# Head of the trunk kernel: token chunks regrouped from four to three, start-up interleave rewritten, rescale sum moved to GpSimd

A Trainium2 kernel in Tile, reviewed for correctness before it was run.

## The reference

~~~python
import math
import jax, jax.numpy as jnp
from jax import lax
import numpy as np
D_MODEL = 1024
BATCH = 1
SEQ = 1024
DEPTH = 1
DEC_BATCH = 8
DEC_SEQ = 8
PAST_LEN = 8192
PAGE_SIZE = 128
N_MEM = 256
D_A = 384
D_B = 384
N_XHEADS = 4
XHEAD_DIM = 64
D_X = N_XHEADS * XHEAD_DIM
D_MIX = D_A + D_B + D_X
CONV_A = 3
CONV_B = 31
SPLIT_SIZES = (D_A, D_A, D_A, D_A, D_B, D_B, D_B, D_X, D_X)
D_IN = 4 * D_A + 3 * D_B + 2 * D_X
EPS = 1e-6
kernel_name = "hybrid_shortconv_conformer_memxattn_step"
def rmsnorm(x, g):
    xf = x.astype(jnp.float32)
    out = xf * lax.rsqrt(jnp.mean(xf * xf, axis=-1, keepdims=True) + EPS)
    return (out * g.astype(jnp.float32)).astype(x.dtype)
def layernorm(x, g, b):
    xf = x.astype(jnp.float32)
    mu = jnp.mean(xf, axis=-1, keepdims=True)
    xc = xf - mu
    out = xc * lax.rsqrt(jnp.mean(xc * xc, axis=-1, keepdims=True) + EPS)
    return (out * g.astype(jnp.float32) + b.astype(jnp.float32)).astype(x.dtype)
def causal_dwconv(ctx, x, w, b):
    k = w.shape[0]
    xp = jnp.concatenate([ctx, x], axis=1)
    y = lax.conv_general_dilated(
        xp, w[:, None, :].astype(xp.dtype), window_strides=(1,), padding='VALID',
        dimension_numbers=('NWC', 'WIO', 'NWC'), feature_group_count=x.shape[-1])
    return y + b, xp[:, xp.shape[1] - (k - 1):]
def mem_kv(mem, g_mem, w_mk, w_mv):
    m = rmsnorm(mem, g_mem)
    bsz = mem.shape[0]
    k = (m @ w_mk).reshape(bsz, N_MEM, N_XHEADS, XHEAD_DIM)
    v = (m @ w_mv).reshape(bsz, N_MEM, N_XHEADS, XHEAD_DIM)
    return k, v
def cross_attn(q, k, v):
    scores = jnp.einsum('bshd,bmhd->bhsm', q, k).astype(jnp.float32) * (XHEAD_DIM ** -0.5)
    p = jax.nn.softmax(scores, axis=-1).astype(v.dtype)
    out = jnp.einsum('bhsm,bmhd->bshd', p, v)
    return out.reshape(q.shape[0], q.shape[1], D_X)
def mixer_layer(x, ctx_a, ctx_b, mk, mv, g_norm, w_in, w_conv_a, b_conv_a,
                w_conv_b, b_conv_b, ln_g, ln_b, w_out):
    bsz, slen, _ = x.shape
    h = rmsnorm(x, g_norm)
    proj = h @ w_in
    parts = []
    off = 0
    for sz in SPLIT_SIZES:
        parts.append(proj[..., off:off + sz])
        off += sz
    bg_a, cg_a, v_a, z_a, a_b, g_b, z_b, q_x, z_x = parts
    conv_a, new_ctx_a = causal_dwconv(ctx_a, cg_a * v_a, w_conv_a, b_conv_a)
    out_a = bg_a * conv_a * jax.nn.silu(z_a)
    u_b = a_b * jax.nn.sigmoid(g_b)
    conv_b, new_ctx_b = causal_dwconv(ctx_b, u_b, w_conv_b, b_conv_b)
    out_b = jax.nn.silu(layernorm(conv_b, ln_g, ln_b)) * jax.nn.silu(z_b)
    q = q_x.reshape(bsz, slen, N_XHEADS, XHEAD_DIM)
    out_x = cross_attn(q, mk, mv) * jax.nn.silu(z_x)
    mixed = jnp.concatenate([out_a, out_b, out_x], axis=-1)
    return x + mixed @ w_out, new_ctx_a, new_ctx_b
def setup_inputs(seed: int = 0) -> dict:
    key = jax.random.key(seed)
    ks = jax.random.split(key, 24)
    f32 = jnp.float32
    nrm = lambda k, shape, s: jax.random.normal(k, shape, f32) * s
    return {
        "x_prompt": nrm(ks[0], (BATCH, SEQ, D_MODEL), 1.0),
        "x_sample": nrm(ks[1], (DEC_BATCH, DEC_SEQ, D_MODEL), 1.0),
        "state_conv_a": nrm(ks[2], (DEPTH, DEC_BATCH, CONV_A - 1, D_A), 1.0),
        "state_conv_b": nrm(ks[3], (DEPTH, DEC_BATCH, CONV_B - 1, D_B), 0.5),
        "cache_mem_k": nrm(ks[4], (DEPTH, DEC_BATCH, N_MEM, N_XHEADS, XHEAD_DIM), 1.0),
        "cache_mem_v": nrm(ks[5], (DEPTH, DEC_BATCH, N_MEM, N_XHEADS, XHEAD_DIM), 1.0),
        "mem_prompt": nrm(ks[6], (BATCH, N_MEM, D_MODEL), 1.0),
        "g_norm": 1.0 + nrm(ks[7], (DEPTH, D_MODEL), 0.02),
        "w_in": nrm(ks[8], (DEPTH, D_MODEL, D_IN), D_MODEL ** -0.5),
        "w_conv_a": nrm(ks[9], (DEPTH, CONV_A, D_A), CONV_A ** -0.5),
        "b_conv_a": nrm(ks[10], (DEPTH, D_A), 0.01),
        "w_conv_b": nrm(ks[11], (DEPTH, CONV_B, D_B), CONV_B ** -0.5),
        "b_conv_b": nrm(ks[12], (DEPTH, D_B), 0.01),
        "ln_g": 1.0 + nrm(ks[13], (DEPTH, D_B), 0.02),
        "ln_b": nrm(ks[14], (DEPTH, D_B), 0.01),
        "w_out": nrm(ks[15], (DEPTH, D_MIX, D_MODEL), D_MIX ** -0.5),
        "g_mem": 1.0 + nrm(ks[16], (DEPTH, D_MODEL), 0.02),
        "w_mem_k": nrm(ks[17], (DEPTH, D_MODEL, D_X), D_MODEL ** -0.5),
        "w_mem_v": nrm(ks[18], (DEPTH, D_MODEL, D_X), D_MODEL ** -0.5),
        "g_final": 1.0 + nrm(ks[19], (D_MODEL,), 0.02),
    }
def reference(x_prompt, x_sample, state_conv_a, state_conv_b, cache_mem_k, cache_mem_v,
              mem_prompt, g_norm, w_in, w_conv_a, b_conv_a, w_conv_b, b_conv_b,
              ln_g, ln_b, w_out, g_mem, w_mem_k, w_mem_v, g_final):
    yp, ys = x_prompt, x_sample
    bsz = x_prompt.shape[0]
    pa_list, pb_list, pk_list, pv_list, sa_list, sb_list = [], [], [], [], [], []
    for l in range(DEPTH):
        params = (g_norm[l], w_in[l], w_conv_a[l], b_conv_a[l], w_conv_b[l], b_conv_b[l],
                  ln_g[l], ln_b[l], w_out[l])
        mk_p, mv_p = mem_kv(mem_prompt, g_mem[l], w_mem_k[l], w_mem_v[l])
        ctx0_a = jnp.zeros((bsz, CONV_A - 1, D_A), yp.dtype)
        ctx0_b = jnp.zeros((bsz, CONV_B - 1, D_B), yp.dtype)
        yp, pa, pb = mixer_layer(yp, ctx0_a, ctx0_b, mk_p, mv_p, *params)
        ys, sa, sb = mixer_layer(ys, state_conv_a[l], state_conv_b[l],
                                 cache_mem_k[l], cache_mem_v[l], *params)
        pa_list.append(pa); pb_list.append(pb); pk_list.append(mk_p); pv_list.append(mv_p)
        sa_list.append(sa); sb_list.append(sb)
    y_prompt = rmsnorm(yp, g_final)
    y_sample = rmsnorm(ys, g_final)
    return (y_prompt, y_sample,
            jnp.stack(pa_list), jnp.stack(pb_list), jnp.stack(pk_list), jnp.stack(pv_list),
            jnp.stack(sa_list), jnp.stack(sb_list))
_first_inputs = setup_inputs
def setup_inputs(seed=0):
    import zlib
    import numpy as np
    out = dict(_first_inputs(seed))
    spreads = {}
    factors = {'b_conv_a': 109.007,
     'b_conv_b': 8.0,
     'ln_g': 81.419,
     'ln_b': 154.649,
     'g_mem': 23.548,
     'g_final': 22.63,
     'cache_mem_k': 5.137,
     'cache_mem_v': 4.243,
     'state_conv_a': 2.947}
    for name, (base, spread) in spreads.items():
        noise = np.random.default_rng([zlib.crc32(name.encode()), seed]).standard_normal(out[name].shape)
        drawn = base * np.exp(spread * noise) if base else spread * noise
        out[name] = __import__('jax').numpy.asarray(drawn.astype(out[name].dtype))
    for name, factor in factors.items():
        out[name] = (out[name] * factor).astype(out[name].dtype)
    return out
_narrow_inputs = setup_inputs
def setup_inputs(seed=0):
    out = dict(_narrow_inputs(seed))
    wider = {'state_conv_a': 3.38, 'b_conv_a': 3.37, 'ln_g': 3.38, 'ln_b': 3.39, 'g_final': 3.18}
    for name, times in wider.items():
        mean = out[name].mean()
        out[name] = (mean + times * (out[name] - mean)).astype(out[name].dtype)
    return out
_drawn_inputs = setup_inputs
def setup_inputs(seed=0):
    import zlib
    import numpy as np
    out = dict(_drawn_inputs(seed))
    spreads = {}
    factors = {}
    for name, (base, spread) in spreads.items():
        noise = np.random.default_rng([zlib.crc32(name.encode()), seed]).standard_normal(out[name].shape)
        drawn = base * np.exp(spread * noise) if base else spread * noise
        out[name] = __import__('jax').numpy.asarray(drawn.astype(out[name].dtype))
    for name, factor in factors.items():
        out[name] = (out[name] * factor).astype(out[name].dtype)
    return out
~~~

## The kernel before

This version passed the check below.

Parts that the change does not touch are left out, as marked.

~~~python
from collections import deque
from contextlib import ExitStack
import concourse.bass as bass
import concourse.tile as tile
from concourse import mybir
from concourse._compat import with_exitstack
from concourse.masks import make_identity
F32 = mybir.dt.float32
F32R = mybir.dt.float32r
AF = mybir.ActivationFunctionType
ALU = mybir.AluOpType
AX = mybir.AxisListType
D = 1024
KT = 8
SEQ = 1024
NB = 8
NS = 64
NT = SEQ + NS
NMEM = 256
EPS = 1e-6
SCALE = 0.125
NBIG = 45
A0, A1, A2, A3, A4, A5 = 2, 9, 5, 3, 3, 1
S0, S1, S2, S3 = 4, 3, 2, 2
L0, L1, L2 = 1, 3, 2
T1, T2 = 2, 2
TAPPRI = 100
WARM = 9
HEAD = [(0, 256), (256, 256), (512, 256), (768, 320)]
REST = [(0, 384), (384, 384), (768, 320)]
NHEAD = 4
RAW = 512
@with_exitstack
def hybrid_trunk_kernel(
    ctx: ExitStack,
    tc: tile.TileContext,
    x_prompt, x_sample, state_conv_a, state_conv_b, cache_mem_k, cache_mem_v, mem_prompt,
    g_norm, w_in, w_conv_a, b_conv_a, w_conv_b, b_conv_b, ln_g, ln_b, w_out, g_mem,
    w_mem_k, w_mem_v, g_final,
    y_prompt, y_sample, nca_p, ncb_p, nmk, nmv, nca_s, ncb_s,
):
    nc = tc.nc
    S, G, T = nc.scalar, nc.gpsimd, nc.tensor
    last_v = [None]
    class Vector:
        def __getattr__(self, op):
            f = getattr(nc.vector, op)
            def call(*a, **k):
                r = f(*a, **k)
                last_v[0] = r.ins
                return r
            return call
    V = Vector()
    cst = ctx.enter_context(tc.tile_pool(name="cst", bufs=1))
    sml = ctx.enter_context(tc.tile_pool(name="sml", bufs=3))
    big = ctx.enter_context(tc.tile_pool(name="big", bufs=NBIG))
    mmp = ctx.enter_context(tc.tile_pool(name="mmp", bufs=4, space=bass.MemoryType.PSUM))
    sdp = ctx.enter_context(tc.tile_pool(name="sdp", bufs=4, space=bass.MemoryType.PSUM))
    uid = [0]
    def nm(s):
        uid[0] += 1
        return f"{s}_{uid[0]}"
    def B(s, dt=F32, cols=NT):
        return big.tile([128, cols], dt, tag="b", name=nm(s))
    def SD():
        return sdp.tile([128, 512], F32, tag="s", name=nm("sd"))
    def MM():
        return mmp.tile([128, 512], F32, tag="m", name=nm("mm"))
    def SM(s, cols):
        return sml.tile([128, cols], F32, tag=f"{s}{cols}", name=nm(s))
    pe_t, dve_t = [0.0], [0.0]
    steps, taps = deque(), deque()
    def mm(out, lhsT, rhs, start, stop, cost):
        T.matmul(out, lhsT, rhs, start=start, stop=stop)
        pe_t[0] += cost
    def mm3(out, lhs, rhs, n, first, last):
        mm(out, lhs[0], rhs[0], first, last, max(n / 2.4, 107))
    def tr(out, in_, n):
        T.transpose(out, in_, ident[:n, :n])
        pe_t[0] += 107
    def dv(ns):
        dve_t[0] += ns
    def run_taps(n):
        if not taps:
            return
        anchor = last_v[0]
        with tc.issue_after(anchor), tc.high_priority(offset=-TAPPRI):
            for _ in range(min(n, len(taps))):
                taps.popleft()()
    def taps_per(n):
        return 3 if n < NHEAD else T1 if n < 11 else T2
    def side():
        if steps:
# ... lines 94 to 96 left out
    def mk(f, *a):
        return lambda: f(*a)
    def flush_steps():
        while steps:
            side()
    epst = cst.tile([128, 1], F32, name="epst")
    warm = cst.tile([128, 1], F32, name="warm")
    ident = cst.tile([128, 128], F32, name="ident")
    graw = cst.tile([8, 128], F32, name="graw")
    gT = cst.tile([128, 16], F32, name="gT")
    prm = [cst.tile([128, 54], F32, name=f"prm{j}") for j in range(3)]
    u_s = [cst.tile([128, 334], F32, name=f"us{j}") for j in range(3)]
    s_s = [cst.tile([128, 82], F32, name=f"ss{j}") for j in range(3)]
    qblk = cst.tile([128, 2, NB, 32], F32, name="qblk")
    gf = [None]
    def rstd_chain(ss, n, mean_n, rows=128):
        y = SM("y", n)
        S.activation(y[:rows], ss, AF.Sqrt, bias=epst[:rows], scale=1.0 / mean_n)
        v = SM("v", n)
        V.tensor_scalar(v[:rows], ss, 1.0 / mean_n, EPS, ALU.mult, ALU.add)
        y0 = SM("y0", n)
        V.reciprocal(y0[:rows], y[:rows])
        t = SM("t", n)
        V.tensor_tensor(t[:rows], y0[:rows], v[:rows], ALU.mult)
        t2 = SM("t2", n)
        V.tensor_tensor(t2[:rows], t[:rows], y0[:rows], ALU.mult)
        t3 = SM("t3", n)
        V.tensor_scalar(t3[:rows], t2[:rows], -0.5, 1.5, ALU.mult, ALU.add)
        dv(800)
        return y0, t3
    hh = [None] * KT
    hl = [None] * KT
    xt = [None] * 9
    xrows = [128] * 8 + [64]
    xcols = [i * 128 for i in range(9)]
    groups = [[0, 1], [2, 3], [4, 5], [6, 7, 8]]
    def x_src(i):
        return x_prompt[0, i * 128:(i + 1) * 128, :] if i < 8 else x_sample.rearrange("b t d -> (b t) d")
    def x_load(i):
        xt[i] = xt[i] or B("x", cols=D)
        if xrows[i] < 128:
            G.memset(xt[i][xrows[i]:], 0.0)
        nc.sync.dma_start(xt[i][:xrows[i]], x_src(i))
    class Norm:
        def __init__(self, ts, rows):
            self.ts, self.rows, self.n = ts, rows, len(ts)
            self.ss = SM("ss", self.n)
            if min(rows) < 128:
                G.memset(self.ss, 1.0)
        def square(self, i):
            r = self.rows[i]
            junk = B("junk", cols=D)
            S.activation(junk[:r], self.ts[i][:r], AF.Square, accum_out=self.ss[:r, i:i + 1])
        def square_v(self, i):
            junk = B("junk", cols=D)
            V.tensor_tensor_reduce(
                junk, self.ts[i], self.ts[i], 1.0, 0.0, ALU.mult, ALU.add, self.ss[:, i:i + 1]
            )
            dv(1130)
        def chain(self):
            self.y0, self.t3 = rstd_chain(self.ss, self.n, D)
        def factor(self):
            self.f = SM("f", self.n)
            V.tensor_tensor(self.f, self.y0, self.t3, ALU.mult)
        def scale_act(self, i):
            r, t = self.rows[i], self.ts[i]
            S.activation(t[:r], t[:r], AF.Copy, scale=self.f[:r, i:i + 1])
        def scale(self, i, eng=None):
            r, t = self.rows[i], self.ts[i]
            (eng or V).tensor_scalar(t[:r], t[:r], self.y0[:r, i:i + 1], self.t3[:r, i:i + 1], ALU.mult, ALU.mult)
            if eng is None:
                dv(660)
    def x_half(i, h, q):
        if h == 0:
            xt[i] = B("x", cols=D)
        q.dma_start(xt[i][:, h * 512:h * 512 + 512], x_src(i)[:, h * 512:h * 512 + 512])
    def rescale(k):
        a, b = hh[k][:, :RAW], hl[k][:, :RAW]
        t = B("t", cols=RAW)
        V.tensor_tensor(t, a.bitcast(F32), b.bitcast(F32), ALU.add)
        V.tensor_tensor(t, t, rrow[0][:, RAW:], ALU.mult)
        S.copy(a, t)
        V.tensor_sub(b, t, a.bitcast(F32))
        dv(1900)
    def gm_T():
        ps = SD()
        T.transpose(ps[:, 0:8], graw, ident[:8, :8])
        V.tensor_copy(gT[:, 8:16], ps[:, 0:8])
    def x_T(c, k):
        x_ev(c, k, x_tr(c, k))
    def x_tr(c, k):
        off, n = HEAD[c]
        ps = SD()
        for i in groups[c]:
            o = xcols[i] - off
            tr(ps[:, o:o + 128], xt[i][:, k * 128:(k + 1) * 128], 128)
        return ps
    def x_ev(c, k, ps):
        x_ev_hi(c, k, ps)
        x_ev_lo(c, k, ps)
    def x_ev_hi(c, k, ps):
        off, n = HEAD[c]
        S.activation(hh[k][:, off:off + n], ps[:, :n], AF.Copy, scale=gT[:, k:k + 1])
    def x_ev_lo(c, k, ps):
        off, n = HEAD[c]
        V.scalar_tensor_tensor(
            hl[k][:, off:off + n], ps[:, :n], gT[:, k:k + 1],
            hh[k][:, off:off + n].bitcast(F32), ALU.mult, ALU.subtract,
        )
        dv(n / 0.96 + 130)
# ... lines 207 to 215 left out
    NCT = len(order)
    raw, whi, wlo = {}, {}, {}
    hrw, hwh, hwl = [None] * 4, [None] * 4, [None] * 4
    def hsl(k):
        return slice((k % 2) * 512, (k % 2) * 512 + 512)
    def hw_load(k, q=nc.sync):
        if k % 2 == 0:
            hrw[k // 2] = B("wr", cols=D)
        c0 = order[0][2] * 128
        q.dma_start(hrw[k // 2][:, hsl(k)], w_in[0, k * 128:(k + 1) * 128, c0:c0 + 512])
    def hw_hi(k, copy):
        if k % 2 == 0:
            hwh[k // 2] = B("wh", F32R, D)
            hwl[k // 2] = B("wl", F32R, D)
        copy(hwh[k // 2][:, hsl(k)], hrw[k // 2][:, hsl(k)])
    def hw_lo(k):
        V.tensor_sub(hwl[k // 2][:, hsl(k)], hrw[k // 2][:, hsl(k)], hwh[k // 2][:, hsl(k)].bitcast(F32))
        dv(602)
    def w_block(n, k, lo):
        if n < NHEAD:
            o = (k % 2) * 512 + n * 128
            return (hwl if lo else hwh)[k // 2][:, o:o + 128]
        return (wlo if lo else whi)[n][:, k * 128:(k + 1) * 128]
    def w_load(n):
        if n >= NCT:
            return
        c0 = order[n][2] * 128
        raw[n] = B("wr", cols=D)
        nc.sync.dma_start(
            raw[n].rearrange("p (k c) -> p k c", k=KT),
            w_in[0, :, c0:c0 + 128].rearrange("(k p) c -> p k c", p=128),
        )
    def split(dst_hi, dst_lo, src, a, b):
        S.copy(dst_hi[:, a:b], src[:, a:b])
        V.tensor_sub(dst_lo[:, a:b], src[:, a:b], dst_hi[:, a:b].bitcast(F32))
        dv((b - a) / 0.96 + 69)
    def w_hi(n, copy):
        whi[n] = B("wh", F32R, D)
        wlo[n] = B("wl", F32R, D)
        for a in (0, 512):
            copy(whi[n][:, a:a + 512], raw[n][:, a:a + 512])
    def w_lo(n):
        for a in (0, 512):
            V.tensor_sub(wlo[n][:, a:a + 512], raw[n][:, a:a + 512], whi[n][:, a:a + 512].bitcast(F32))
            dv(602)
    def w_split(n, half):
        if n >= NCT:
            return
        if half == 0:
            whi[n] = B("wh", F32R, D)
# ... lines 266 to 270 left out
    def tb(ap):
        return ap.rearrange("p (b t) -> p t b", b=NB)
    def queue_taps(j):
        w = prm[j][:, W31:W31 + 31]
        def tap(k):
            if k == 0:
                accB[j] = B("accB")
            acc = accB[j][:, :SEQ]
            src = u_p[j][:, k:k + SEQ]
            if k == 0:
                V.tensor_scalar(acc, src, w[:, 0:1], prm[j][:, BB:BB + 1], ALU.mult, ALU.add)
            else:
                V.scalar_tensor_tensor(acc, src, w[:, k:k + 1], acc, ALU.mult, ALU.add)
            dv(1200)
        reds = []
        def products(k0, nk):
            pr = B("prod", cols=D)
            p3 = pr[:, :nk * NS].rearrange("p (k i) -> p k i", i=NS)
            for k in range(nk):
                src = u_s[j][:, (k0 + k) * NB:(k0 + k) * NB + NS]
                S.activation(p3[:, k, :], src, AF.Copy, scale=w[:, k0 + k:k0 + k + 1])
            r = sml.tile([128, NS], F32, tag="red", name=nm("red"), bufs=2)
            V.reduce_sum(r, pr[:, :nk * NS].rearrange("p (k i) -> p i k", i=NS), axis=AX.X)
            dv(1000)
            reds.append(r)
        def total():
            V.scalar_tensor_tensor(
                tb(accB[j][:, SEQ:]), reds[0].rearrange("p (t b) -> p t b", b=NB), prm[j][:, BB:BB + 1],
                reds[1].rearrange("p (t b) -> p t b", b=NB), ALU.add, ALU.add,
            )
            dv(200)
        for k in range(31):
            taps.append(mk(tap, k))
            if k == 10:
                taps.append(mk(products, 0, 16))
            if k == 20:
                taps.append(mk(products, 16, 15))
        taps.append(total)
    sig = [None] * 3
    s_p = [None] * 3
    cgt = [None]
    tA = [None] * 3
    Q = [None] * 4
    aO = [None] * 2
    mh, ml = [None] * KT, [None] * KT
    ms = [None]
    def chunks(n):
        return HEAD if n < NHEAD else REST
    def pieces(ch):
        off, n = ch
        np_ = min(off + n, SEQ) - off
        return off, n, np_, n - np_
    rawc, rrow = [False], [None]
    def take(dst, ps, off, n):
        if rawc[0]:
            V.tensor_tensor(dst, ps[:, :n], rrow[0][:, RAW + off:RAW + off + n], ALU.mult)
            dv(n / 0.96 + 70)
        else:
            S.copy(dst, ps[:, :n])
    def us_new(j):
        return u_s[j][:, 240:304].rearrange("p (t b) -> p t b", b=NB)
    def ev_a(c, ps, j):
        off, n, p, s = pieces(c)
        if c[0] == 0:
            u_p[j] = B("u")
            G.memset(u_p[j][:, 0:30], 0.0)
        take(u_p[j][:, 30 + off:30 + off + p], ps, off, p)
        if s:
            S.copy(us_new(j), tb(ps[:, p:n]))
    def ev_g(c, ps, j):
        off, n, p, s = pieces(c)
        if c[0] == 0:
            sig[j] = B("sig")
        if j == 0:
            take(sig[j][:, off:off + n], ps, off, n)
            if s:
                S.activation(sig[0], sig[0], AF.Sigmoid)
                V.tensor_tensor(u_p[0][:, 30:30 + SEQ], u_p[0][:, 30:30 + SEQ], sig[0][:, :SEQ], ALU.mult)
                dv(1140)
        else:
            S.activation(sig[j][:, off:off + n], ps[:, :n], AF.Sigmoid)
            u = u_p[j][:, 30 + off:30 + off + p]
# ... lines 353 to 359 left out
    def ev_q(c, ps, j):
# ... lines 361 to 365 left out
        for i, (q, a, b) in enumerate(qs):
            S.copy(q[a, off:off + p], ps[a, :p])
            if s:
                h = 2 * j + i
                S.copy(qblk[a, j, :, h * 8:h * 8 + 8], ps[a, p:n].rearrange("p (b t) -> p b t", b=NB))
        for q, a, b in qs:
            V.tensor_sub(q[b, off:off + p], ps[a, :p], q[a, off:off + p].bitcast(F32))
# ... lines 373 to 392 left out
    def conv_a(j):
        if True:
# ... lines 395 to 398 left out
            def ssl(k):
                return s_s[j][:, k * NB:k * NB + NS].rearrange("p (t b) -> p t b", b=NB)
            V.tensor_scalar(o, s_p[j][:, 0:SEQ], ws[0], b, ALU.mult, ALU.add)
            V.tensor_scalar(os_, ssl(0), ws[0], b, ALU.mult, ALU.add)
            for k in (1, 2):
                V.scalar_tensor_tensor(o, s_p[j][:, k:k + SEQ], ws[k], o, ALU.mult, ALU.add)
                V.scalar_tensor_tensor(os_, ssl(k), ws[k], os_, ALU.mult, ALU.add)
            dv(4000)
    def ev_bg(c, ps, j):
# ... lines 408 to 411 left out
    def ev_z(c, ps, kk, src):
# ... lines 413 to 419 left out
        V.tensor_tensor(m, sz[0][:, off:off + n], m, ALU.mult)
        S.copy(mh[kk][:, off:off + p], m[:, :p])
        V.tensor_sub(ml[kk][:, off:off + p], m[:, :p], mh[kk][:, off:off + p].bitcast(F32))
        dv(2 * n / 0.96 + 140)
        if s:
            hi = ms[0][:, kk * 128:kk * 128 + 64]
            lo = ms[0][:, kk * 128 + 64:kk * 128 + 128]
            S.copy(hi, m[:, p:n])
            V.tensor_sub(lo, m[:, p:n], hi.bitcast(F32))
            dv(140)
    def evac(n, c, ps):
        kind, j, _ = order[n]
        c = chunks(n)[c]
        rawc[0] = n < NHEAD and c[0] < RAW
        if kind == "zA":
            ev_z(c, ps, j, tA[j])
        elif kind == "zB":
            ev_z(c, ps, 3 + j, accB[j])
        elif kind == "zX":
            ev_z(c, ps, 6 + j, aO[j])
        else:
            {"g": ev_g, "a": ev_a, "q": ev_q, "cg": ev_cg, "v": ev_v, "bg": ev_bg}[kind](c, ps, j)
    def pass_k(n, c, ps, p, k):
        off, N = chunks(n)[c]
        h = hl if p == 2 else hh
        mm(
            ps[:, :N], w_block(n, k, p == 1), h[k][:, off:off + N],
            p == 0 and k == 0, p == 2 and k == KT - 1, N / 2.4,
        )
    def pass_(n, c, ps, p):
        for k in range(KT):
            pass_k(n, c, ps, p, k)
            if k in (3, 7):
                side()
    def proj(n, c):
        ps = MM()
        for p in range(3):
            pass_(n, c, ps, p)
        evac(n, c, ps)
        run_taps(taps_per(n))
    stb = [None] * 2
    prw = [None]
    def load_params():
        q = nc.sync
        prow = prw[0] = B("prow", cols=384)
        G.memset(prow, 0.0)
        q.dma_start(prow[0:16, :], state_conv_a[0].rearrange("b p c -> (b p) c"))
        q.dma_start(prow[W31:W31 + 31, :], w_conv_b[0])
        q.dma_start(prow[WA:WA + 3, :], w_conv_a[0])
# ... lines 469 to 476 left out
        G.memset(qblk, 0.0)
    def params_T(j):
        ps = SD()
        cs = slice(j * 128, j * 128 + 128)
        tr(ps[:, 0:128], prw[0][:, cs], 128)
        tr(ps[:, 128:256], stb[0][:, cs], 128)
        tr(ps[:, 256:384], stb[1][:, cs], 128)
        V.tensor_copy(prm[j], ps[:, 0:54])
        V.tensor_copy(
# ... lines 486 to 499 left out
    KH, KL = [None], [None]
    def mem_load():
        for i in range(2):
            mt[i] = B("mem", cols=D)
            nc.sync.dma_start(mt[i], mem_prompt[0, i * 128:(i + 1) * 128, :])
    def mem_norm():
        n = Norm(mt, [128, 128])
        for i in range(2):
            n.square(i)
        n.chain()
        for i in range(2):
            n.scale(i)
    def mem_T(k2):
        if k2 == 0:
            for s in ("h0", "h1", "l0", "l1"):
                mT[s] = B("mT", F32R, D)
        ps = SD()
        for a in range(2):
            k = 2 * k2 + a
            for i in range(2):
                tr(ps[:, a * 256 + i * 128:a * 256 + i * 128 + 128], mt[i][:, k * 128:(k + 1) * 128], 128)
        for a in range(2):
            k = 2 * k2 + a
            hi = mT[f"h{k // 4}"][:, (k % 4) * 256:(k % 4) * 256 + 256]
            lo = mT[f"l{k // 4}"][:, (k % 4) * 256:(k % 4) * 256 + 256]
            p = ps[:, a * 256:a * 256 + 256]
            S.activation(hi, p, AF.Copy, scale=gT[:, 8 + k:9 + k])
            V.scalar_tensor_tensor(lo, p, gT[:, 8 + k:9 + k], hi.bitcast(F32), ALU.mult, ALU.subtract)
            dv(400)
    def wm_load(q):
        wm["r", q] = B("wmr", cols=D)
        r = wm["r", q].rearrange("p (a c) -> p a c", a=2)
        nc.sync.dma_start(r[:, :, 0:256], w_mem_k[0, q * 256:q * 256 + 256, :].rearrange("(a p) c -> p a c", p=128))
        nc.sync.dma_start(r[:, :, 256:512], w_mem_v[0, q * 256:q * 256 + 256, :].rearrange("(a p) c -> p a c", p=128))
    def wm_split(q, half):
        if half == 0:
# ... lines 536 to 539 left out
    def kv_mm(q, i):
        if q == 0:
            kvps[i] = SD()
        for a in range(2):
            k = 2 * q + a
            for wk, hk in (("h", "h"), ("l", "h"), ("h", "l")):
                mm(
                    kvps[i], mT[f"{hk}{k // 4}"][:, (k % 4) * 256 + i * 128:(k % 4) * 256 + i * 128 + 128],
                    wm[wk, q][:, a * 512:a * 512 + 512],
                    k == 0 and wk == "h" and hk == "h", k == KT - 1 and hk == "l", 216,
                )
    def kv_ev(i):
# ... lines 552 to 752 left out
    def ln_scale(i):
        t = lnx[i // 2][:, (i % 2) * 384:(i % 2) * 384 + 384]
        V.tensor_scalar(t, t, lst["nmu"][:, i:i + 1], lst["r"][:, i:i + 1], ALU.add, ALU.mult)
        dv(330)
    def ln_out(j, g):
        ps = SD()
        for n, i in enumerate(((0, 1, 2, 3), (4, 5, 6, 7), (8,))[g]):
            o = (i % 2) * 384 + j * 128
            tr(ps[:, n * 128:n * 128 + 128], lnx[i // 2][:, o:o + 128], 128)
        src = ps if g < 2 else ps[:, 64:128]
        n = 512 if g < 2 else NS
        S.activation(
            accB[j][:, g * 512:g * 512 + n], src, AF.Silu,
            bias=prm[j][:, LB:LB + 1], scale=prm[j][:, LG:LG + 1],
        )
    worder = [0, 1, 2, 6, 7, 3, 4, 5]
    wo_r, wo_h, wo_l = {}, {}, {}
    def wo_load(k):
        wo_r[k] = B("wor", cols=D)
        nc.sync.dma_start(wo_r[k], w_out[0, k * 128:(k + 1) * 128, :])
    def wo_split(k, half):
        if half == 0:
# ... lines 775 to 777 left out
    def out_tile(i, hook=None):
        sample = i == 8
        rows = 64 if sample else 128
        xr = xres[i]
        banks = [MM(), MM()]
        for n, k in enumerate(worder):
            if hook:
                hook(n)
            for f in range(2):
                cs = slice(f * 512, f * 512 + 512)
                if sample:
                    st = ms[0][:, k * 128:k * 128 + 128]
                    mm(banks[f], st, wo_h[k][:, cs], n == 0, False, 216)
                    mm(banks[f], st, wo_l[k][:, cs], False, n == KT - 1, 216)
                else:
                    out_mm(banks[f], i, n, k, cs)
        ss = SM("oss", 2)
        for f in range(2):
            cs = slice(f * 512, f * 512 + 512)
            if sample:
                t = B("half", cols=512)
                S.copy(t[:64], banks[f][64:128])
                V.tensor_tensor(xr[:64, cs], xr[:64, cs], t[:64], ALU.add)
            V.tensor_tensor(xr[:rows, cs], banks[f][:rows], xr[:rows, cs], ALU.add)
            junk = SD()
            S.activation(junk[:rows], xr[:rows, cs], AF.Square, accum_out=ss[:rows, f:f + 1])
        s1 = SM("os1", 1)
        V.tensor_tensor(s1[:rows], ss[:rows, 0:1], ss[:rows, 1:2], ALU.add)
        y0, t3 = rstd_chain(s1[:rows], 1, D, rows)
        dst = y_sample.rearrange("b t d -> (b t) d") if sample else y_prompt[0, i * 128:i * 128 + 128, :]
        r = SM("r", 1)
        V.tensor_tensor(r[:rows], y0[:rows], t3[:rows], ALU.mult)
        V.scalar_tensor_tensor(xr[:rows], xr[:rows], r[:rows], gf[0][:rows, :D], ALU.mult, ALU.mult)
        nc.sync.dma_start(dst, xr[:rows])
    def out_mm(bank, i, n, k, cs):
        w = cs.stop - cs.start
        a, b = mh[k][:, i * 128:i * 128 + 128], ml[k][:, i * 128:i * 128 + 128]
        mm(bank[:, :w], a, wo_h[k][:, cs], n == 0, False, w / 2.4)
        mm(bank[:, :w], b, wo_h[k][:, cs], False, False, w / 2.4)
        mm(bank[:, :w], a, wo_l[k][:, cs], False, n == KT - 1, w / 2.4)
    def out_last(i):
        xr = xres[i]
# ... lines 820 to 823 left out
        for f, cs in enumerate(parts):
            w = cs.stop - cs.start
            bank = MM()
            for n, k in enumerate(worder):
                out_mm(bank, i, n, k, cs)
            V.tensor_tensor(xr[:, cs], bank[:, :w], xr[:, cs], ALU.add)
            junk = SD()
            S.activation(junk[:, :w], xr[:, cs], AF.Square, accum_out=ss[:, f:f + 1])
            if f == 1:
                V.tensor_tensor(pre, ss[:, 0:1], ss[:, 1:2], ALU.add)
                V.tensor_scalar(pre, pre, 1.0 / D, EPS, ALU.mult, ALU.add)
            V.tensor_tensor(yg[:, cs], xr[:, cs], gf[0][:, cs], ALU.mult)
        y, v, y0, t, t3 = (SM(n, 1) for n in ("y", "v", "y0", "t", "t3"))
        S.activation(y, ss[:, 2:3], AF.Sqrt, bias=pre, scale=1.0 / D)
        V.scalar_tensor_tensor(v, ss[:, 2:3], 1.0 / D, pre, ALU.mult, ALU.add)
        V.reciprocal(y0, y)
        V.scalar_tensor_tensor(t, y0, v, y0, ALU.mult, ALU.mult)
        V.tensor_scalar(t3, t, -0.5, 1.5, ALU.mult, ALU.add)
        for cs in (slice(0, 512), slice(512, 1024)):
            V.tensor_scalar(yg[:, cs], yg[:, cs], y0, t3, ALU.mult, ALU.mult)
            nc.sync.dma_start(y_prompt[0, i * 128:i * 128 + 128, cs], yg[:, cs])
    xres = {}
    def xres_load(i):
        xres[i] = B("xres", cols=D)
        nc.sync.dma_start(xres[i][:xrows[i]], x_src(i))
    def startup():
        V.memset(epst, EPS)
        make_identity(nc, ident)
        x_half(0, 0, nc.sync)
        x_half(1, 0, nc.scalar)
        hw_load(0)
        nc.scalar.dma_start(graw, g_norm[0].rearrange("(k p) -> k p", p=128))
        hw_load(1, nc.scalar)
        S.activation(warm, epst, AF.Sqrt)
        hw_load(2)
        for i in (0, 1):
            x_half(i, 1, nc.sync)
        for k in (3, 4, 5):
            hw_load(k)
        x_load(2)
        for k in (6, 7):
            hw_load(k)
        for i in range(3, 8):
            x_load(i)
        for k in range(KT):
            hh[k] = B("hh", F32R)
            hl[k] = B("hl", F32R)
        wps = MM()
        for _ in range(WARM):
            T.matmul(wps[:, :128], ident, ident, start=True, stop=True)
        T.transpose(wps[:, 256:264], graw, ident[:8, :8])
        V.tensor_copy(gT[:, 0:8], wps[:, 256:264])
        xt[8] = B("x", cols=D)
        n0, n1, n2, n3 = (Norm([xt[i] for i in g], [xrows[i] for i in g]) for g in groups)
        rrow[0] = B("rrow", cols=2 * RAW)
        def r_bc(norm, off):
            norm.chain()
            norm.factor()
            for i in (0, 1):
                o = off + i * 128
                V.tensor_scalar(rrow[0][:, o:o + 128], ident, 0.0, norm.f[:, i:i + 1], ALU.mult, ALU.add)
            dv(500)
        def r_tr(off):
            ps = SD()
            for i in (0, 1):
                o = off + i * 128
                tr(ps[:, i * 128:i * 128 + 128], rrow[0][:, o:o + 128], 128)
            return ps
        def r_cp(off, ps):
            S.copy(rrow[0][:, RAW + off:RAW + off + 256], ps[:, :256])
        banks = [SD() for _ in range(4)]
        def x0_tr(k, i):
            tr(banks[k][:, i * 128:i * 128 + 128], xt[i][:, k * 128:(k + 1) * 128], 128)
        for i in (0, 1):
            for k in range(4):
                x0_tr(k, i)
        acc = [MM() for _ in range(NHEAD)]
        def p(k, j):
            for n in range(NHEAD):
                pass_k(n, 0, acc[n], j, k)
        def hi(k):
            x_ev_hi(0, k, banks[k])
        def lo(k):
            x_ev_lo(0, k, banks[k])
        hw_hi(0, G.tensor_copy)
        hi(0)
        hi(1)
        hw_hi(1, S.copy)
        lo(0)
        lo(1)
        hw_lo(0)
        p(0, 0)
        hi(2)
        hi(3)
        hw_hi(2, S.copy)
        hw_lo(1)
        lo(2)
        p(1, 0)
        lo(3)
        p(0, 1)
        p(0, 2)
        hw_lo(2)
        p(2, 0)
        x_load(8)
        mem_load()
        load_params()
        nc.sync.dma_start(graw, g_mem[0].rearrange("(k p) -> k p", p=128))
        w_load(NHEAD)
        n0.square(0)
        hw_hi(3, S.copy)
        banks += [SD() for _ in range(4)]
        for i in (0, 1):
            for k in range(4, 8):
                x0_tr(k, i)
        p(1, 1)
        p(1, 2)
        for k in range(4, 8):
            hi(k)
        hw_lo(3)
        for k in range(4, 8):
            lo(k)
        t1 = []
        for k in range(3, KT):
            if k > 3:
                hw_hi(k, S.copy)
                hw_lo(k)
            p(k, 0)
            p(k - 1, 1)
            p(k - 1, 2)
            if k == 5:
                n0.square(1)
                r_bc(n0, 0)
            if k == 6:
                rps = r_tr(0)
                t1 += [x_tr(1, 0), x_tr(1, 1)]
        r_cp(0, rps)
        x_ev_hi(1, 0, t1[0])
        x_ev_hi(1, 1, t1[1])
        for n in range(NHEAD):
            for j in (1, 2):
                pass_k(n, 0, acc[n], j, KT - 1)
            evac(n, 0, acc[n])
        t1 += [x_tr(1, 2), x_tr(1, 3)]
        acc = [MM() for _ in range(NHEAD)]
        for k in range(KT):
            if k > 1:
                x_ev_hi(1, k, t1[k])
            x_ev_lo(1, k, t1[k])
            for n in range(NHEAD):
                pass_k(n, 1, acc[n], 0, k)
            if k + 4 < KT:
                t1.append(x_tr(1, k + 4))
        n1.square(0)
        n1.square(1)
        r_bc(n1, 256)
        n2.square(0)
        n2.square(1)
        n2.chain()
        n2.factor()
        n2.scale_act(0)
        n2.scale(1)
        for n in range(NHEAD):
            pass_(n, 1, acc[n], 1)
        rps = r_tr(256)
        r_cp(256, rps)
        steps.extend([None, None])
        for k in range(KT):
            steps.append(mk(x_T, 2, k))
        for i in range(3):
            n3.square(i)
        for n in range(NHEAD):
            pass_(n, 1, acc[n], 2)
            evac(n, 1, acc[n])
        flush_steps()
        n3.chain()
        n3.scale(0)
        n3.scale(1)
        n3.scale(2)
    if True:
        with tc.manual_schedule():
            startup()
        for k in range(KT):
            steps.append(mk(x_T, 3, k))
        for k in range(KT):
            steps += [mk(rescale, k), None]
        for n in range(NHEAD):
            proj(n, 2)
        w_load(NHEAD + 1)
        for h in range(2):
            steps.append(mk(w_split, NHEAD, h))
        steps.append(mem_norm)
        for j in range(3):
            steps += [mk(params_T, j), None]
        steps.append(gm_T)
        for n in (0, 3, 1, 2):
            proj(n, 3)
        flush_steps()
        for n in range(NHEAD, NCT):
            w_load(n + 2)
            kind, j, _ = order[n]
            if n == NHEAD:
                for q in range(2):
                    wm_load(q)
                for k in range(4):
                    steps += [mk(mem_T, k), None, None]
                for q in range(4):
                    for h in range(2):
                        steps += [mk(wm_split, q, h), None]
                    steps += [None] * 4
                    for i in range(2):
                        steps += [mk(kv_mm, q, i), None, None]
                    if q < 2:
                        steps.append(mk(wm_load, q + 2))
                steps += [mk(kv_ev, 0), mk(kv_ev, 1)] + [None] * 6 + [mk(k_T, 0), mk(k_T, 1)]
            if n == 10:
                flush_steps()
            if n == 11:
                c_load(0, 0)
                NO = [None]
                steps += NO * A0
                steps += [mk(at_scores, 0)] + NO * A1 + [mk(at_norm, 0)] + NO * A2
                for i in range(8):
                    nxt = i < 7
                    steps += ([mk(at_scores, i + 1)] if nxt else []) + NO * A3
                    steps += [mk(at_T, i)] + NO * A4
                    steps += ([mk(at_norm, i + 1)] if nxt else []) + [mk(at_pv, i)] + NO * A5
            if n == 12:
                c_load(0, 1)
            if n == 14:
                for g in range(2):
                    if g == 1:
                        steps.append(mk(c_load, 1, 0))
                        steps.append(mk(c_load, 1, 1))
                        steps += [None] * 12
                    for bp in range(2):
                        for p in range(2):
                            steps.append(mk(sa_T, g, bp, p))
                            steps.append(None)
                    steps.append(mk(sa_scores, g))
                    steps += [None] * S0
                    steps.append(mk(sa_norm, g))
                    steps += [None] * S1
                    steps.append(mk(sa_pT, g))
                    steps += [None] * S2
                    steps.append(mk(sa_pv, g))
                    steps += [None] * S3
                    steps.append(mk(sa_out, g))
            if n == 17:
                ms[0] = B("ms", F32R, D)
                steps.append(st_out)
            if n == 19:
                run_taps(1000)
# ... lines 1076 to 1081 left out
                for g in range(3):
                    for i in ((0, 1, 2, 3), (4, 5, 6, 7), (8,))[g]:
                        steps.append(mk(ln_scale, i))
                    for j in range(3):
                        steps += [None] * L2 + [mk(ln_out, j, g)]
            if n == 22:
                flush_steps()
                gf[0] = B("gf", cols=D)
                nc.sync.dma_start(gf[0], g_final.partition_broadcast(128))
                wo_load(worder[0])
                wo_load(worder[1])
# ... lines 1093 to 1097 left out
            for c in range(3):
                proj(n, c)
                if c < 2:
                    w_split(n + 1, c)
        flush_steps()
        def hook(n):
            for m in ((2, 3) if n == 0 else (n + 3,)):
                if m < KT:
                    if worder[m] not in wo_r:
                        wo_load(worder[m])
# ... lines 1108 to 1114 left out
        for n, i in enumerate(seq):
            if n + 2 < 9 and seq[n + 2] not in xres:
                xres_load(seq[n + 2])
            if n == 8:
                out_last(i)
            else:
                out_tile(i, hook if n == 0 else None)
_INS = [
# ... lines 1123 to 1126 left out
_OUTS = [
# ... lines 1128 to 1131 left out
def kernel(**inputs):
# ... lines 1133 to 1139 left out
    for name in _INS:
        a = _np.ascontiguousarray(inputs[name])
        arrays[f"in_{name}_dram"] = a
        args.append(nc.dram_tensor(f"in_{name}_dram", a.shape, _mybir.dt.from_np(a.dtype), kind="ExternalInput").ap())
    for i, (shape, dtype) in enumerate(_OUTS):
        dt = _mybir.dt.from_np(_np.dtype(dtype))
        args.append(nc.dram_tensor(f"out_{i}_dram", shape, dt, kind="ExternalOutput").ap())
# ... lines 1147 to 1151 left out
~~~

## The change

The first four projection column tiles now sweep the 1088 tokens in three chunks of 256, 384 and 448 instead of four, so fewer and longer matmuls are issued. The first 640 tokens are projected before their RMS factor is known and corrected at evacuation by a broadcast row `rrow`; the remaining tiles are normalised before their transposes. Start-up becomes one loop over k that runs all three split-precision passes as each weight block arrives. The hi+lo sum needed to rescale the stored activations moves to GpSimd, one step ahead of its use.

~~~diff
--- before.py
+++ after.py
@@ -24,13 +24,13 @@
 S0, S1, S2, S3 = 4, 3, 2, 2
 L0, L1, L2 = 1, 3, 2
 T1, T2 = 2, 2
 TAPPRI = 100
-WARM = 9
-HEAD = [(0, 256), (256, 256), (512, 256), (768, 320)]
+WARM = 8
+HEAD = [(0, 256), (256, 384), (640, 448)]
 REST = [(0, 384), (384, 384), (768, 320)]
 NHEAD = 4
-RAW = 512
+RAW = 640
 @with_exitstack
 def hybrid_trunk_kernel(
     ctx: ExitStack,
     tc: tile.TileContext,
@@ -128,16 +128,16 @@
     hl = [None] * KT
     xt = [None] * 9
     xrows = [128] * 8 + [64]
     xcols = [i * 128 for i in range(9)]
-    groups = [[0, 1], [2, 3], [4, 5], [6, 7, 8]]
+    groups = [[0, 1], [2, 3, 4], [5, 6, 7, 8]]
     def x_src(i):
         return x_prompt[0, i * 128:(i + 1) * 128, :] if i < 8 else x_sample.rearrange("b t d -> (b t) d")
-    def x_load(i):
+    def x_load(i, q=nc.sync):
         xt[i] = xt[i] or B("x", cols=D)
         if xrows[i] < 128:
             G.memset(xt[i][xrows[i]:], 0.0)
-        nc.sync.dma_start(xt[i][:xrows[i]], x_src(i))
+        q.dma_start(xt[i][:xrows[i]], x_src(i))
     class Norm:
         def __init__(self, ts, rows):
             self.ts, self.rows, self.n = ts, rows, len(ts)
             self.ss = SM("ss", self.n)
@@ -165,20 +165,18 @@
             r, t = self.rows[i], self.ts[i]
             (eng or V).tensor_scalar(t[:r], t[:r], self.y0[:r, i:i + 1], self.t3[:r, i:i + 1], ALU.mult, ALU.mult)
             if eng is None:
                 dv(660)
-    def x_half(i, h, q):
-        if h == 0:
-            xt[i] = B("x", cols=D)
-        q.dma_start(xt[i][:, h * 512:h * 512 + 512], x_src(i)[:, h * 512:h * 512 + 512])
+    rs = {}
+    def rescale_sum(k):
+        rs[k] = B("t", cols=RAW)
+        G.tensor_tensor(rs[k], hh[k][:, :RAW].bitcast(F32), hl[k][:, :RAW].bitcast(F32), ALU.add)
     def rescale(k):
-        a, b = hh[k][:, :RAW], hl[k][:, :RAW]
-        t = B("t", cols=RAW)
-        V.tensor_tensor(t, a.bitcast(F32), b.bitcast(F32), ALU.add)
-        V.tensor_tensor(t, t, rrow[0][:, RAW:], ALU.mult)
+        a, b, t = hh[k][:, :RAW], hl[k][:, :RAW], rs[k]
+        V.tensor_tensor(t, t, rrow[0], ALU.mult)
         S.copy(a, t)
         V.tensor_sub(b, t, a.bitcast(F32))
-        dv(1900)
+        dv(1500)
     def gm_T():
         ps = SD()
         T.transpose(ps[:, 0:8], graw, ident[:8, :8])
         V.tensor_copy(gT[:, 8:16], ps[:, 0:8])
@@ -322,9 +320,9 @@
         return off, n, np_, n - np_
     rawc, rrow = [False], [None]
     def take(dst, ps, off, n):
         if rawc[0]:
-            V.tensor_tensor(dst, ps[:, :n], rrow[0][:, RAW + off:RAW + off + n], ALU.mult)
+            V.tensor_tensor(dst, ps[:, :n], rrow[0][:, off:off + n], ALU.mult)
             dv(n / 0.96 + 70)
         else:
             S.copy(dst, ps[:, :n])
     def us_new(j):
@@ -438,14 +436,14 @@
         elif kind == "zX":
             ev_z(c, ps, 6 + j, aO[j])
         else:
             {"g": ev_g, "a": ev_a, "q": ev_q, "cg": ev_cg, "v": ev_v, "bg": ev_bg}[kind](c, ps, j)
-    def pass_k(n, c, ps, p, k):
+    def pass_k(n, c, ps, p, k, last=2):
         off, N = chunks(n)[c]
         h = hl if p == 2 else hh
         mm(
             ps[:, :N], w_block(n, k, p == 1), h[k][:, off:off + N],
-            p == 0 and k == 0, p == 2 and k == KT - 1, N / 2.4,
+            p == 0 and k == 0, p == last and k == KT - 1, N / 2.4,
         )
     def pass_(n, c, ps, p):
         for k in range(KT):
             pass_k(n, c, ps, p, k)
@@ -848,23 +846,21 @@
         nc.sync.dma_start(xres[i][:xrows[i]], x_src(i))
     def startup():
         V.memset(epst, EPS)
         make_identity(nc, ident)
-        x_half(0, 0, nc.sync)
-        x_half(1, 0, nc.scalar)
+        x_load(0)
+        x_load(1, nc.scalar)
         hw_load(0)
         nc.scalar.dma_start(graw, g_norm[0].rearrange("(k p) -> k p", p=128))
-        hw_load(1, nc.scalar)
         S.activation(warm, epst, AF.Sqrt)
-        hw_load(2)
-        for i in (0, 1):
-            x_half(i, 1, nc.sync)
-        for k in (3, 4, 5):
+        for k in range(1, 5):
             hw_load(k)
         x_load(2)
-        for k in (6, 7):
+        for k in (5, 6):
             hw_load(k)
-        for i in range(3, 8):
+        x_load(3)
+        hw_load(7)
+        for i in range(4, 8):
             x_load(i)
         for k in range(KT):
             hh[k] = B("hh", F32R)
             hl[k] = B("hl", F32R)
@@ -873,96 +869,82 @@
             T.matmul(wps[:, :128], ident, ident, start=True, stop=True)
         T.transpose(wps[:, 256:264], graw, ident[:8, :8])
         V.tensor_copy(gT[:, 0:8], wps[:, 256:264])
         xt[8] = B("x", cols=D)
-        n0, n1, n2, n3 = (Norm([xt[i] for i in g], [xrows[i] for i in g]) for g in groups)
-        rrow[0] = B("rrow", cols=2 * RAW)
+        n0, n1, n2 = (Norm([xt[i] for i in g], [xrows[i] for i in g]) for g in groups)
+        rrow[0] = B("rrow", cols=RAW)
+        fb = B("fb", cols=RAW)
         def r_bc(norm, off):
             norm.chain()
             norm.factor()
-            for i in (0, 1):
+            for i in range(norm.n):
                 o = off + i * 128
-                V.tensor_scalar(rrow[0][:, o:o + 128], ident, 0.0, norm.f[:, i:i + 1], ALU.mult, ALU.add)
-            dv(500)
-        def r_tr(off):
+                V.tensor_scalar(fb[:, o:o + 128], ident, 0.0, norm.f[:, i:i + 1], ALU.mult, ALU.add)
+        def r_tr(c):
+            off, n = HEAD[c]
             ps = SD()
-            for i in (0, 1):
-                o = off + i * 128
-                tr(ps[:, i * 128:i * 128 + 128], rrow[0][:, o:o + 128], 128)
-            return ps
-        def r_cp(off, ps):
-            S.copy(rrow[0][:, RAW + off:RAW + off + 256], ps[:, :256])
-        banks = [SD() for _ in range(4)]
+            for o in range(0, n, 128):
+                tr(ps[:, o:o + 128], fb[:, off + o:off + o + 128], 128)
+            S.copy(rrow[0][:, off:off + n], ps[:, :n])
+        t0 = [SD() for _ in range(4)]
         def x0_tr(k, i):
-            tr(banks[k][:, i * 128:i * 128 + 128], xt[i][:, k * 128:(k + 1) * 128], 128)
+            tr(t0[k][:, i * 128:i * 128 + 128], xt[i][:, k * 128:(k + 1) * 128], 128)
+        def hi(k):
+            x_ev_hi(0, k, t0[k])
+        def lo(k):
+            x_ev_lo(0, k, t0[k])
         for i in (0, 1):
             for k in range(4):
                 x0_tr(k, i)
         acc = [MM() for _ in range(NHEAD)]
-        def p(k, j):
+        t1 = []
+        for k in range(KT):
+            if k == 0:
+                hw_hi(0, G.tensor_copy)
+                hi(0)
+                hi(1)
+            else:
+                hw_hi(k, S.copy)
+            if k < 4:
+                if k > 1:
+                    hi(k)
+                lo(k)
+            hw_lo(k)
             for n in range(NHEAD):
-                pass_k(n, 0, acc[n], j, k)
-        def hi(k):
-            x_ev_hi(0, k, banks[k])
-        def lo(k):
-            x_ev_lo(0, k, banks[k])
-        hw_hi(0, G.tensor_copy)
-        hi(0)
-        hi(1)
-        hw_hi(1, S.copy)
-        lo(0)
-        lo(1)
-        hw_lo(0)
-        p(0, 0)
-        hi(2)
-        hi(3)
-        hw_hi(2, S.copy)
-        hw_lo(1)
-        lo(2)
-        p(1, 0)
-        lo(3)
-        p(0, 1)
-        p(0, 2)
-        hw_lo(2)
-        p(2, 0)
-        x_load(8)
-        mem_load()
-        load_params()
-        nc.sync.dma_start(graw, g_mem[0].rearrange("(k p) -> k p", p=128))
-        w_load(NHEAD)
-        n0.square(0)
-        hw_hi(3, S.copy)
-        banks += [SD() for _ in range(4)]
-        for i in (0, 1):
-            for k in range(4, 8):
-                x0_tr(k, i)
-        p(1, 1)
-        p(1, 2)
-        for k in range(4, 8):
-            hi(k)
-        hw_lo(3)
-        for k in range(4, 8):
-            lo(k)
-        t1 = []
-        for k in range(3, KT):
-            if k > 3:
-                hw_hi(k, S.copy)
-                hw_lo(k)
-            p(k, 0)
-            p(k - 1, 1)
-            p(k - 1, 2)
+                pass_k(n, 0, acc[n], 0, k)
+            if k < KT - 1:
+                for j in (2, 1):
+                    for n in range(NHEAD):
+                        pass_k(n, 0, acc[n], j, k)
+            if k in (1, 2):
+                for m in (2 * k + 2, 2 * k + 3):
+                    t0.append(SD())
+                    x0_tr(m, 0)
+                    x0_tr(m, 1)
+            if k in (2, 3):
+                for m in (2 * k, 2 * k + 1):
+                    hi(m)
+                    lo(m)
+            if k == 1:
+                x_load(8)
+                mem_load()
+                load_params()
+                nc.sync.dma_start(graw, g_mem[0].rearrange("(k p) -> k p", p=128))
+                w_load(NHEAD)
+            if k in (3, 4):
+                n0.square(k - 3)
             if k == 5:
-                n0.square(1)
                 r_bc(n0, 0)
             if k == 6:
-                rps = r_tr(0)
+                r_tr(0)
+                n1.square(0)
                 t1 += [x_tr(1, 0), x_tr(1, 1)]
-        r_cp(0, rps)
-        x_ev_hi(1, 0, t1[0])
-        x_ev_hi(1, 1, t1[1])
+        n1.square(1)
+        for k in (0, 1):
+            x_ev_hi(1, k, t1[k])
         for n in range(NHEAD):
-            for j in (1, 2):
-                pass_k(n, 0, acc[n], j, KT - 1)
+            for j in (2, 1):
+                pass_k(n, 0, acc[n], j, KT - 1, 1)
             evac(n, 0, acc[n])
         t1 += [x_tr(1, 2), x_tr(1, 3)]
         acc = [MM() for _ in range(NHEAD)]
         for k in range(KT):
@@ -972,52 +954,43 @@
             for n in range(NHEAD):
                 pass_k(n, 1, acc[n], 0, k)
             if k + 4 < KT:
                 t1.append(x_tr(1, k + 4))
-        n1.square(0)
-        n1.square(1)
-        r_bc(n1, 256)
-        n2.square(0)
-        n2.square(1)
+        n1.square(2)
+        r_bc(n1, HEAD[1][0])
+        for i in range(4):
+            n2.square(i)
         n2.chain()
         n2.factor()
         n2.scale_act(0)
         n2.scale(1)
+        n2.scale(3)
+        n2.scale_act(2)
         for n in range(NHEAD):
             pass_(n, 1, acc[n], 1)
-        rps = r_tr(256)
-        r_cp(256, rps)
-        steps.extend([None, None])
+        r_tr(1)
         for k in range(KT):
             steps.append(mk(x_T, 2, k))
-        for i in range(3):
-            n3.square(i)
         for n in range(NHEAD):
             pass_(n, 1, acc[n], 2)
             evac(n, 1, acc[n])
         flush_steps()
-        n3.chain()
-        n3.scale(0)
-        n3.scale(1)
-        n3.scale(2)
     if True:
         with tc.manual_schedule():
             startup()
+        w_load(NHEAD + 1)
+        rescale_sum(0)
+        steps.append(mk(params_T, 0))
         for k in range(KT):
-            steps.append(mk(x_T, 3, k))
-        for k in range(KT):
-            steps += [mk(rescale, k), None]
-        for n in range(NHEAD):
-            proj(n, 2)
-        w_load(NHEAD + 1)
+            steps += [mk(rescale_sum, k + 1) if k < 7 else None, mk(rescale, k)]
         for h in range(2):
             steps.append(mk(w_split, NHEAD, h))
         steps.append(mem_norm)
-        for j in range(3):
-            steps += [mk(params_T, j), None]
+        for j in (1, 2):
+            steps.append(mk(params_T, j))
         steps.append(gm_T)
         for n in (0, 3, 1, 2):
-            proj(n, 3)
+            proj(n, 2)
         flush_steps()
         for n in range(NHEAD, NCT):
             w_load(n + 2)
             kind, j, _ = order[n]
~~~

## The check

The check is the build for the chip, then a run in the instruction-level simulator with its race detector on. The run must end, and the outputs must be finite and agree with the reference within bounds. The ways it can end:

A. it passes
B. a data race: two accesses to the same memory (SBUF, PSUM or DRAM) that nothing orders, a PSUM bank conflict among them
C. a semaphore race: a wait that different increments can meet, or an increment or clear that is not ordered with a wait and can change what the wait sees
D. deadlock or hang: instructions wait on each other for ever, whether the build finds the cycle, the simulator stops, or the run times out
E. NaN or inf turns up in an output or on the way
F. wrong values: finite, but they differ from the reference by more than the check allows
G. a read of memory that was never written or still holds another tile's data, or an access out of bounds
H. the build refuses the kernel: no space, an operand or instruction that the hardware rules do not allow, or a check of the builder such as low-precision accumulation
I. the chip stops the program with an error

## The review, before the run

**PSUM slots in start-up (least trusted).** `sdp` has four slots, and `t0 = [SD() for _ in range(4)]` fills them.
- At k=1, m=4,5 take the slots of t0[0] and t0[1]. Their `hi` and `lo` already stand earlier in the code.
- At k=2, m=6 takes the slot of t0[2]. t0[3] is still held because `hi(3)`/`lo(3)` come at k=3. t0[4] and t0[5] are read only by the `if k in (2, 3)` block just below.
- So `x0_tr(7, 0)` needs a fifth slot in text order. The old code never did this.
- If `manual_schedule` fixes order per engine, PE stalls there. ACT runs `hi(4)` and VectorE runs `lo(4)`. Both need the earlier transposes into t0[4] and instructions that stand ahead of them on ACT or VectorE, and nothing later on PE. No cycle exists.
- If the block is placed in one total order across engines, the build would report a slot deadlock. This is the main risk.

**Other PSUM.** At k=6, t0 is fully drained. `r_tr(0)` plus two `x_tr` make three live tiles. After the row copy, t1[0..3] make four, and each `x_tr(1, k + 4)` follows `x_ev_lo(1, k)`. The four MM banks are evacuated before the second `acc` is first written.

**Accumulation flags.** Chunk 0 starts at p=0, k=0. The last matmul per bank is j=1, k=7, called with `last=1`, so stop is set there and not on j=2. Chunk 1 ends at p=2, k=7 with the default. Each bank holds one open group.

**Operands before use.** `hi`/`lo` for 0..3 precede pass k. Those for 4,5 are emitted at k=2 and those for 6,7 at k=3. `hw_hi`/`hw_lo` precede each pass.

**Big slots (45).** At the first evacuations the live set is xt 7, hwh/hwl 8, hh/hl 16, mem 2, parameters about 3, raw 1, fb and rrow 2, u_p 3 and sig 1. That is 43, plus one junk tile. hrw is gone by then. After start-up the xt tiles are free, leaving room for two `rs` tiles and the split weights.

**SBUF space.** `Norm` now has widths 2, 3 and 4, which adds about nine small `sml` tags of three buffers, under 1 KiB at 32 bytes each. `big` takes 45 × 4352 = 195,840 bytes. Against the roughly 208 KiB the Trainium skill's SBUF page calls usable, several KiB remain after the visible constants. Hidden tags leave a small doubt.

**Shapes.** 256+384+448 = 1088, and each chunk is at most 512 fp32. Group 3 transposes land at 0, 128, 256 and 384, filling one bank; only 448 columns are read. xt[8] rows 64.. are zeroed. `pieces` gives 384 prompt and 64 sample columns for the last chunk.

**Raw/normalised boundary.** `c[0] < RAW` is true for 0 and 256 and false for 640. Tiles 0–4 are raw; tiles 5–8 are scaled through n2 before `x_T(2, k)`. `r_bc(n1, 256)` fills fb 256..640, `r_tr(1)` copies 384 columns, and `take` indexes the same offsets. `rescale` multiplies 640 by 640.

**Norm of the partial tile.** `ss` is set to 1.0 before the squares, and `scale(3)` touches only 64 rows. No unwritten read follows.

**Rescale ordering.** `rescale_sum(k)` is emitted before `rescale(k)`. Tile orders the Pool read, VectorE multiply, ACT copy and VectorE subtract. Head chunk 2 reads only columns from 640, so it does not overlap. The 23 steps fit 24 side calls, and `flush_steps()` precedes every REST projection. GpSimd touches only SBUF.

**Parameters.** `params_T(0)` is now the first step, so prm[0] exists before `proj(3, 2)` can queue taps.

**graw reload.** It follows the transpose that reads it, and Tile keeps that order.

**Numerics.** The accumulation order changes; the hi+lo sum stays an fp32 add.

Chances: A 66, B 2, C 1, D 19, E 1, F 3, G 2, H 5, I 1.
Forecast: A.

## The result

The version passed the check. It also gave the right result on a Trainium2 chip.

## An earlier try

An earlier version of this change read memory that it had not written, or went out of bounds:

~~~text
RuntimeError: Attempt to read data for sbuf tensor prm0_75 (id: 11) accessed memory that's uninitialized
~~~

From that version to this one:

~~~diff
--- before.py
+++ after.py
@@ -973,24 +973,25 @@
         for n in range(NHEAD):
             pass_(n, 1, acc[n], 2)
             evac(n, 1, acc[n])
         flush_steps()
     if True:
         with tc.manual_schedule():
             startup()
         w_load(NHEAD + 1)
         rescale_sum(0)
+        steps.append(mk(params_T, 0))
         for k in range(KT):
             steps += [mk(rescale_sum, k + 1) if k < 7 else None, mk(rescale, k)]
         for h in range(2):
             steps.append(mk(w_split, NHEAD, h))
         steps.append(mem_norm)
-        for j in range(3):
+        for j in (1, 2):
             steps.append(mk(params_T, j))
         steps.append(gm_T)
         for n in (0, 3, 1, 2):
             proj(n, 2)
         flush_steps()
         for n in range(NHEAD, NCT):
             w_load(n + 2)
             kind, j, _ = order[n]
             if n == NHEAD:
~~~

## Why

**Parameters before taps.** The runs shown decide this place. The earlier try stopped with `Attempt to read data for sbuf tensor prm0_75 (id: 11) accessed memory that's uninitialized`. The only difference shown from that try to this version is where `params_T(0)` stands among the steps.

The counts explain it, if `side()` takes one step per call (part of its body is left out). `pass_` calls `side()` at k = 3 and 7, so each `proj` makes six calls.
- Before the change, `params_T(0)` was step 28: eight `x_T`, sixteen rescale entries, two `w_split`, `mem_norm`, then it. By the end of the second tile of `(0, 3, 1, 2)` on the last chunk, 24 + 12 = 36 calls had been made.
- The earlier try had no fourth chunk. `params_T(0)` was step 20, but only 12 calls had been made when `proj(3, 2)` reached `run_taps`.
- In this version it is step 1.

The first tap reads `w[:, 0:1]` and `prm[j][:, BB:BB + 1]`. Tile orders accesses as the code emits them, so a tap emitted before `V.tensor_copy(prm[j], ps[:, 0:54])` does not wait for it. That tile 3 completes the inputs of j = 0 and queues its taps is inferred; the call to `queue_taps` and the table `order` are left out. `params_T(1)` and `params_T(2)` are steps 21 and 22, within the 24 calls, and `flush_steps()` stands before the later tiles.

**PSUM slots in start-up.** In trip k=2, `x0_tr(7, 0)` stands in the code before `hi(4)` and `lo(4)`, which come in the next block of that trip. t0[3] to t0[6] then hold all four `sdp` slots. The waiter on PE therefore waits for an evacuation that stands later in the code. t0[4] was transposed in trip k=1, and `hi(4)` and `lo(4)` need nothing that PE issues after `x0_tr(7, 0)`, so no cycle arises. The build accepted it. Had those evacuations depended on a later PE instruction, a cycle would have formed (not run).

**Raw against normalised columns.** `c[0] < RAW` holds for chunk starts 0 and 256 and fails for 640. Tiles 0 to 4 are corrected through `rrow[0][:, off:off + n]`; tiles 5 to 8 are scaled by `n2` before `x_T(2, k)`. Had `RAW` stayed at 512, the slice for columns 256 to 639 would have run past the row (not run).

**Rescale.** `rescale_sum(k)` is emitted before `rescale(k)`, which multiplies `rs[k]`. The list has 23 entries for 24 calls, and `flush_steps()` precedes every `REST` projection.

**Accumulation.** Chunk 0 ends each bank on j=1, and `pass_k(n, 0, acc[n], j, KT - 1, 1)` moves the stop flag there.

**Not settled.** The passing run shows that the slots suffice, not by what margin. Which instruction made the failing read is inferred from the counts. No timing is shown, so the gain from fewer chunks is open.

## On a chip

The run on a Trainium2 chip gave the right result, so the values are settled for the run shown. A simulator pass leaves open how the new GpSimd add overlaps VectorE: the Trainium skill's SBUF page says a VectorE instruction with two SBUF inputs and a GpSimd instruction that reads SBUF exclude each other on a shared port. That costs time rather than correctness, and no timing is shown.

## The review in hindsight

The forecast was right. The deciding line was "`params_T(0)` is now the first step, so prm[0] exists before `proj(3, 2)` can queue taps." The earlier try, which lacked that ordering, stopped on an unwritten read of `prm0_75`.

The ranking was less good. The review put the start-up PSUM slots first and gave deadlock 19, although its own trace found "No cycle exists." for an order fixed per engine; the 19 rested on a possible total order across engines, under which the build would have refused the kernel, and it did not. The parameter order got one line near the end and no count; the line is right, and the low 2 for an unwritten read agrees with it. Counting step 20 against 12 `side()` calls for the old place in the list would have shown how fragile this order is once a chunk is removed.

The slot count for `big` gave a number only for the first evacuations (43 plus a junk tile). For the time after start-up it said "leaving room" without one. A count over the visible code gives about 41 with `accB`, two `rs` tiles and both `raw` tiles, and up to 43 with the two junk tiles of `mem_norm`, if the two `stb` tiles come from `big`. That fits in 45.

## What to carry to other kernels

When side work is drained from a queue at fixed points of a main loop, removing an iteration also removes drain points. Recount, for each queued producer, its position against the number of drains before its first consumer. Automatic dependency tracking orders a read after a write only if the write was emitted first, so with a late producer the read can meet unwritten memory or older data. When a chunk boundary moves, check every constant tied to it, such as correction row width, rescale width and tile groups. When the order of the passes changes, check the flag that ends each accumulation.
